# A change to a kernel

A Trainium2 kernel in raw Bass. Each change is traced through the code before it is run; then its result is given, and at the end why.

## The inputs

From the reference program:

~~~python
D_MODEL = 2048
BATCH = 1
SEQ = 256
DEPTH = 2
N_META = 16
GRID_W = 64
EPS = 1e-6
NA_HEADS = 8
NA_DIM = 128
NA_WIDTH = NA_HEADS * NA_DIM
WIN_H = 8
WIN_W = 16
NA_QB = 16
NA_KSPAN = NA_QB + WIN_W
ML_HEADS = 4
ML_QK = 128
ML_V = 256
ML_QK_WIDTH = ML_HEADS * ML_QK
ML_WIDTH = ML_HEADS * ML_V
ML_CHUNK = 64
MIX_WIDTH = NA_WIDTH + ML_WIDTH
EVEN_SIZES = (NA_WIDTH, NA_WIDTH, NA_WIDTH, ML_QK_WIDTH, ML_QK_WIDTH, ML_WIDTH, ML_WIDTH, 4 * ML_HEADS)
EVEN_IN = 3 * NA_WIDTH + 2 * ML_QK_WIDTH + 2 * ML_WIDTH + 4 * ML_HEADS
GLA_HEADS = 4
GLA_DK = 256
GLA_DV = 512
GLA_KW = GLA_HEADS * GLA_DK
GLA_VW = GLA_HEADS * GLA_DV
GLA_RANK = 16
GLA_TAU = 16.0
GLA_CHUNK = 64
ODD_SIZES = (GLA_KW, GLA_KW, GLA_VW, GLA_VW, GLA_RANK, GLA_RANK)
ODD_IN = 2 * GLA_KW + 2 * GLA_VW + 2 * GLA_RANK
D_FF = 5632
CONV_W = 3
N_EVEN = (DEPTH + 1) // 2
N_ODD = DEPTH // 2
kernel_name = 'hybrid_natten_mlstm_gla_encoder'
_drawn_inputs = setup_inputs
def setup_inputs(seed: int = 0) -> dict:
    key = jax.random.key(seed)
    ks = jax.random.split(key, 24)
    nrm = lambda kk, shape, scale: jax.random.normal(kk, shape, jnp.float32) * scale
    gain = lambda kk, shape: 1.0 + nrm(kk, shape, 0.02)
    f_bias = jnp.linspace(3.0, 6.0, ML_HEADS, dtype=jnp.float32)
    zeros_h = jnp.zeros((ML_HEADS,), jnp.float32)
    gate_offset = jnp.concatenate([zeros_h, f_bias, zeros_h, f_bias])
    return {
        'x': nrm(ks[0], (BATCH, SEQ, D_MODEL), 1.0),
        'meta_tokens': nrm(ks[1], (N_META, D_MODEL), 1.0),
        'norm_mix': gain(ks[2], (DEPTH, D_MODEL)),
        'norm_ffn': gain(ks[3], (DEPTH, D_MODEL)),
        'ab_w_in': nrm(ks[4], (N_EVEN, D_MODEL, EVEN_IN), D_MODEL ** -0.5),
        'ab_gate_bias': nrm(ks[5], (N_EVEN, 4 * ML_HEADS), 0.01) + gate_offset,
        'ab_q_gain': gain(ks[6], (N_EVEN, NA_DIM)),
        'ab_k_gain': gain(ks[7], (N_EVEN, NA_DIM)),
        'ab_rel_bias': nrm(ks[8], (N_EVEN, NA_HEADS, 2 * WIN_H - 1, 2 * WIN_W - 1), 0.02),
        'ab_ml_gain': gain(ks[9], (N_EVEN, ML_WIDTH)),
        'ab_w_out': nrm(ks[10], (N_EVEN, MIX_WIDTH, D_MODEL), MIX_WIDTH ** -0.5),
        'c_w_in': nrm(ks[11], (N_ODD, D_MODEL, ODD_IN), D_MODEL ** -0.5),
        'c_gate_up': nrm(ks[12], (N_ODD, 2, GLA_RANK, GLA_KW), GLA_RANK ** -0.5),
        'c_gate_bias': nrm(ks[13], (N_ODD, 2, GLA_KW), 0.1),
        'c_head_gain': gain(ks[14], (N_ODD, GLA_VW)),
        'c_w_out': nrm(ks[15], (N_ODD, GLA_VW, D_MODEL), GLA_VW ** -0.5),
        'ffn_w_up': nrm(ks[16], (DEPTH, D_MODEL, 2 * D_FF), D_MODEL ** -0.5),
        'ffn_conv_w': nrm(ks[17], (DEPTH, CONV_W, 2 * D_FF), CONV_W ** -0.5),
        'ffn_conv_b': nrm(ks[18], (DEPTH, 2 * D_FF), 0.01),
        'ffn_w_down': nrm(ks[19], (DEPTH, D_FF, D_MODEL), D_FF ** -0.5),
    }
def setup_inputs(seed=0):
    import zlib
    import numpy as np
    out = dict(_drawn_inputs(seed))
    spreads = {}
    factors = {'ab_q_gain': 8.0,
     'ab_k_gain': 8.0,
     'ab_rel_bias': 49.058,
     'ab_ml_gain': 5.2,
     'c_gate_bias': 2.868,
     'c_head_gain': 19.691,
     'ffn_conv_b': 5.145,
     'norm_ffn': 4.345}
    for name, (base, spread) in spreads.items():
        noise = np.random.default_rng([zlib.crc32(name.encode()), seed]).standard_normal(out[name].shape)
        drawn = base * np.exp(spread * noise) if base else spread * noise
        out[name] = __import__('jax').numpy.asarray(drawn.astype(out[name].dtype))
    for name, factor in factors.items():
        out[name] = (out[name] * factor).astype(out[name].dtype)
    return out
~~~

## The kernel

This version passes the check below. Parts that the changes do not touch are left out, as marked.

~~~python
import numpy as np
import concourse.bass as bass
from concourse import mybir
from contextlib import ExitStack
F32 = mybir.dt.float32
F32R = mybir.dt.float32r
BF16 = mybir.dt.bfloat16
U16 = mybir.dt.uint16
ALU = mybir.AluOpType
ACT = mybir.ActivationFunctionType
AX = mybir.AxisListType
P = 128
D = 2048
KT = D // P
SEQ, META = 256, 16
T = SEQ + META
Q0 = META - 2
# ... lines 18 to 20 left out
NA_HEADS, ML_HEADS, GLA_HEADS = 8, 4, 4
# ... lines 22 to 55 left out
def build(nc, x, meta_tokens, norm_mix, norm_ffn, ab_w_in, ab_gate_bias, ab_q_gain, ab_k_gain,
# ... lines 57 to 86 left out
    ffn(1, 80, Q0, META)
# ... lines 88 to 93 left out
    for g, before in zip(gemms[1:], gemms):
# ... lines 95 to 99 left out
    with ctx:
        place = {"at": 16512}
        def sb(name, shape, dt=F32, at=None):
            size = int(np.prod(shape[1:])) * (2 if dt in (BF16, U16) else 4)
            if at is None:
                at = place["at"]
                place["at"] = (at + size + 31) // 32 * 32
            assert at + size <= 229344, (name, at, size)
            return nc.alloc_sbuf_tensor_at(name, shape, dt, offset=at)
        h = sb("h", [P, KT, T])
        act_hi = sb("act_hi", [P, KT, 2, T // 2], F32R)
        act_lo = sb("act_lo", [P, KT, 2, T // 2], F32R)
        raw = sb("raw", [P, 4, 4 * 256])
        w_hi = sb("w_hi", [P, 4, 4 * 256], F32R)
# ... lines 114 to 119 stand in the diff
        lmask_at = place["at"] - KT * (GATES + LRS) * 4
        lmask = sb("lmask", [P, 7, P], BF16, at=lmask_at)
        tail_at = place["at"]
        tail = sb("tail", [P, T])
# ... lines 124 to 127 left out
        zone = place["at"]
        TB = T * 4
        GE = 48 * T + 3 * D
        proj_all = sb("proj_all", [P, GE + 8 * T], at=zone)
        proj = proj_all[:, 0:48 * T].rearrange("p (k t) -> p k t", t=T)
        v_tok = sb("v_tok", [P, 3, D], at=zone + 48 * TB)
        M = zone + 48 * TB + 3 * D * 4
        row_c = sb("row_c", [P, 2, T], at=M)
        row_f = sb("row_f", [ML_HEADS, 2, T], at=M + 2 * TB)
        row_l = sb("row_l", [ML_HEADS, 2, T], at=M + 4 * TB)
        row_b = sb("row_b", [ML_HEADS, 2, T], at=M + 6 * TB)
        row_m = sb("row_m", [ML_HEADS, 2, T], at=M + 8 * TB)
        ml_x = sb("ml_x", [P, 2, T], at=M + 2 * TB)
        ml_p = sb("ml_p", [P, 2, T], at=M + 4 * TB)
        ml_ptt = sb("ml_ptt", [P, 2, T], at=M + 6 * TB)
        ml_ptr = sb("ml_ptr", [P, T], F32R, at=M + 8 * TB)
        ml_raw = sb("ml_raw", [META, T], at=M + 17 * TB)
        vm_ml = sb("vm_ml", [META, 2, P], at=zone + 4 * TB)
        ml_sum = sb("ml_sum", [P, T], at=M + 9 * TB)
# ... lines 147 to 152 stand in the diff
        row_r = sb("row_r", [P, 2, T], F32R, at=zone + 2 * TB)
        strip = sb("strip", [P, 2, SW], at=M + 10 * TB)
        selrow = sb("selrow", [P, ML_HEADS, P], at=M + 10 * TB + 2 * SW * 4)
        cols = sb("cols", [P, 3, 2, 2, ML_HEADS], at=M + 10 * TB + 2 * SW * 4 + 2048)
        den = sb("den", [P, 8], at=M + 10 * TB + 2 * SW * 4 + 2048 + 192)
        y_ml = sb("y_ml", [P, 8, T], at=zone + 32 * TB)
        q_rev = sb("q_rev", [P, NA_HEADS, 2 * P], at=zone + 24 * TB)
        sq2 = sb("sq2", [P, 2, 2, T], at=M + 2 * TB)
        rt2 = sb("rt2", [P, 2, T], at=M + 10 * TB)
        na_s = sb("na_s", [P, 2, T], at=M + 6 * TB)
        na_p = sb("na_p", [P, 2, T], at=M + 8 * TB)
        pt = sb("pt", [P, 2, 2, T], at=zone + 40 * TB)
        bias = sb("bias", [P, 4, T], at=zone + 44 * TB)
        pt_r = sb("pt_r", [P, 2, T], F32R, at=M + 14 * TB)
        pt_raw = sb("pt_raw", [META, 2, T], at=M + 10 * TB)
        vm_na = sb("vm_na", [META, 2, P], at=M + 12 * TB)
        na_m = sb("na_m", [META, NA_HEADS, META], at=M + 16 * TB)
        na_mt = sb("na_mt", [META, NA_HEADS, META], at=M + 16 * TB + NA_HEADS * META * 4)
# ... lines 171 to 176 stand in the diff
        ge = sb("ge", [P, 2, 2, T], at=zone + 40 * TB)
        gl_e = proj_all[:, GE:GE + 8 * T].rearrange("p (s k j t) -> p s k j t", s=2, k=2, j=2)
        at_t = sb("at_t", [P, 2, 2, T], at=M + 8 * TB)
        at_m = sb("at_m", [P, 2, T], at=M + 12 * TB)
        at_r = sb("at_r", [P, T], F32R, at=M + 18 * TB)
        v_r = sb("v_r", [P, D], F32R, at=zone + 48 * TB)
# ... lines 183 to 189 left out
        kc = sb("kc", [P, 2, 2, T], at=M + 14 * TB)
        MT = max(PARTS)
        g_both = sb("g_both", [P, MT, 2, 2, T // 2], F32R, at=zone)
        g_hi, g_lo = g_both[:, :, 0, :, :], g_both[:, :, 1, :, :]
        acc = sb("acc", [P, 2, 2, T], at=zone + 2 * MT * TB)
        sg = sb("sg", [P, 2, T], at=zone + (2 * MT + 4) * TB)
        gp = sb("gp", [P, 2, T], at=zone + (2 * MT + 6) * TB)
        un = sb("un", [P, 2, 2, T], at=zone + (2 * MT + 8) * TB)
        sq = sb("sq", [P, KT, T], at=zone + 48 * TB)
        tok = sb("tok", [P, 2, D], at=zone)
        tok_m = sb("tok_m", [P, 2, P], at=zone + 16 * TB)
        meta_g = sb("meta_g", [P, KT, META], at=zone + 24 * TB)
        ssq = sb("ssq", [P, 3], at=zone + 25 * TB)
        squared = sb("squared", [P, 2, D], at=zone + 30 * TB)
        squared_m = sb("squared_m", [P, 2 * P], at=zone + 26 * TB)
        stage = sb("stage", [P, 9, P], at=M)
        ostage = sb("ostage", [P, 2, D], at=zone + 48 * TB)
        ostage_b = sb("ostage_b", [P, 256], at=zone + 48 * TB + 2 * D * 4)
        ps = ctx.enter_context(nc.psum_tensor("ps", [P, 8, 512], F32))
        pm = [ps[:, 4 + b, :] for b in range(4)]
        names = {}
        def S(name):
            if name not in names:
                names[name] = ctx.enter_context(nc.semaphore(name))
            return names[name]
        landed = [S(f"weights_landed{j}") for j in range(4)]
        all_sems = """const_done ones_done half_in hi_half split_half meta_done meta_hi meta_ready ssq_ready ssq_spread gain_in param_in conv_in tail_in c_tail_in meta_in gup_in hi_done split_done used bank_free u_ready conv_mid gates_done
            silu_done mid_done mid_split act_chain dve_chain pool_chain xT_done h_dve h_act par_done par_evac
            sq_ready sq_added ss_ready rt_ready rs_ready x_hi act_ready n_ready tail_high tail_split tail_done tail_evac
            vt_done vt_copied qk_sq qk_ss qk_rt qk_ready rq_rt bias_ready
            na_scores na_biased na_max na_exp na_norm na_ptdone na_ptcopied na_pv na_stored mask_done tail_added
# ... lines 221 to 227 stand in the diff
            S(n)
        def bcast(ap, n, at=1):
            dims = [list(v) for v in ap.ap]
            dims.insert(at, [0, n])
            return bass.AP(ap.tensor, ap.offset, dims)
        def parted(ap):
            dims = [list(v) for v in ap.ap]
            step, n = dims.pop()
            return bass.AP(ap.tensor, ap.offset, dims + [[step, 2], [2 * step, n // 2]])
        def strided(ap, dims):
            return bass.AP(ap.tensor, ap.offset, [list(ap.ap[0])] + dims)
# ... lines 239 to 254 left out
        def total_of(ap, l, right):
# ... lines 256 to 262 left out
            return bass.AP(v.tensor, v.offset, dims)
# ... lines 264 to 270 left out
        def woven(hd, j, t0, n, H):
# ... lines 272 to 274 left out
            return bass.AP(proj_all, x0, dims if H == 1 else dims + [[1, H]])
# ... lines 276 to 278 left out
            return proj[:, (2 * hd + e) if e < 2 else (8 + 2 * hd + e - 2), :]
        E_ML, E_NA = list(range(32, 40)), list(range(16, 24))
        GL_TICKS = 80
        GL_VT = {4 * (k + 1): (2 * k, 2 * k + 1) for k in range(8)}
# ... lines 283 to 290 stand in the diff
        def before(t, table):
            return sum((len(v) if isinstance(v, tuple) else 1) for q, v in table.items() if q < t)
        NORM_V = [V_MIX, V_FFN, V_MIX + KT, V_FFN + KT]
        NORM_READY = [0, 32, 48, 80]
# ... lines 295 to 308 left out
        MIX0, UNIT, PER_HEAD = 15, 3, 9
        WEIGH0 = MIX0 + 11
# ... lines 311 to 321 left out
        def at_tick(t, start, every, count):
            n = (t - start) // every
            return n if (t - start) % every == 0 and 0 <= n < count else None
# ... lines 325 to 336 left out
        def _(sp):
# ... lines 338 to 358 left out
            for p in range(KT // 2):
                c0, n = 2 * p * P, 2 * P
                sp.dma_start(tok[:, :, c0:c0 + n],
                             bass.AP(x.tensor, x.offset + c0, [[D, P], [P * D, 2], [1, n]])).then_inc(S(f"tok_in{p}"), 16)
# ... lines 363 to 367 left out
            for v, n in ((norm_ffn, 32), (ab_ml_gain, 8), (c_head_gain, 16), (ab_q_gain, 1), (ab_k_gain, 1), (c_gate_bias, 16)):
                sp.dma_start(stage[at:at + n, 8, :], bass.AP(v.tensor, v.offset, [[P, n], [1, P]])).then_inc(S("param_in"), 16)
# ... lines 370 to 386 left out
        def _(pool):
            chain = Chain(pool, S("pool_chain"))
            g_ = nc.gpsimd
# ... lines 390 to 394 left out
            g_.memset(v_r[:, 1024:2048].bitcast(F32), 0.0).then_inc(S("pads"), 1)
# ... lines 396 to 402 left out
            g_.memset(row_c[:, :, :], 0.0).then_inc(S("pads"), 1)
            chain.link(g_.memset(selrow[:, :, :], 0.0))
            chain.link(g_.affine_select(out=selrow[:, :, :], in_=selrow[:, :, :], compare_op=ALU.not_equal, fill=1.0, base=0,
                                        pattern=[[-1, ML_HEADS], [0, P]], channel_multiplier=1))
            g_.affine_select(out=selrow[:, :, :], in_=selrow[:, :, :], compare_op=ALU.not_equal, fill=1.0, base=-ROW_LO,
                             pattern=[[-1, ML_HEADS], [0, P]], channel_multiplier=1).then_inc(S("sel_done"), 1)
            pool.wait_ge(S("ml_cols"), 1)
            g_.memset(ml_ptr[:, :].bitcast(F32), 0.0).then_inc(S("pads"), 1)
            pool.wait_ge(S("pads"), 3)
            def v_low(n, v):
                pool.wait_ge(S("vt_copied"), n + 1)
                c = VT_COL[n]
                g_.tensor_tensor(v_r[32:32 + META, c:c + P], v[:, n % 2, :], v_r[0:META, c:c + P].bitcast(F32),
                                 ALU.subtract).then_inc(S("v_low"), 1)
                pool.wait_ge(S("v_low"), n + 1)
            for t in range(QK_FIRST):
                for n, _ in EVEN_VT.get(t - 1, ()):
                    v_low(n, vm_ml)
                hd = at_tick(t, WEIGH0 - 1, PER_HEAD, ML_HEADS)
                if hd is not None:
                    pool.wait_ge(S("ml_ptcopied"), 3 * hd + 3)
                    g_.tensor_tensor(ml_ptr[64:64 + META, :], ml_raw[:, :], ml_ptr[0:META, :].bitcast(F32),
                                     ALU.subtract).then_inc(S("ml_ptlow"), 1)
                    pool.wait_ge(S("ml_ptlow"), hd + 1)
                hd = at_tick(t, WEIGH0 + 1, PER_HEAD, ML_HEADS)
                if hd is not None:
# ... lines 429 to 434 stand in the diff
            chain.link(g_.memset(winmask[:, :], 0.0))
            for half_ in range(2):
                w = winmask[64 * half_:64 * half_ + 64, 0:GRID_W - WIN_W]
                chain.link(g_.affine_select(out=w, in_=w, compare_op=ALU.is_ge, fill=NEG,
# ... lines 439 to 441 left out
                chain.link(g_.affine_select(out=w, in_=w, compare_op=ALU.is_gt, fill=NEG,
                                            base=(GRID_W - 1) + WIN_W // 2 - WIN_W, pattern=[[-1, GRID_W - WIN_W]],
                                            channel_multiplier=-1))
            for b in range(4):
                chain.link(g_.memset(bias[:, b, 0:META], 0.0))
            def biased(n):
                pool.wait_ge(S(f"bias_in{n % 4}"), 32 * (n // 4 + 1))
                b = bias[:, n % 4, META:T].rearrange("p (r c) -> p r c", r=ROWS)
                g_.tensor_tensor(b, b, bcast(winmask[:, :], ROWS), ALU.add).then_inc(S("bias_ready"), 1)
# ... lines 451 to 453 left out
            for t in range(META0, EVEN_TICKS):
# ... lines 455 to 458 left out
                if t in WEIGH_AT:
# ... lines 460 to 463 left out
                    g_.tensor_tensor(pt_r[64:64 + META, hd % 2, :], pt_raw[:, hd % 2, :], pt_r[0:META, hd % 2, :].bitcast(F32),
                                     ALU.subtract).then_inc(S("na_ptlow"), 1)
# ... lines 466 to 469 left out
            g_.memset(v_r[:, :].bitcast(F32), 0.0).then_inc(S("pads"), 1)
            pool.wait_ge(S("tail_done"), 2)
            for l in range(7):
                H = LEVELS[l][1]
                m = lmask[:, l, :]
                for d in range(2):
                    hf = m.rearrange("p (g b) -> p g b", b=2 * H)[:, :, (0 if d else H):(H if d else 2 * H)]
                    lo = H if d else 0
                    chain.link(g_.memset(hf, 1.0))
                    chain.link(g_.affine_select(out=hf, in_=hf, compare_op=ALU.is_ge, fill=0.0, base=-lo,
                                                pattern=[[-2 * H, P // (2 * H)], [0, H]], channel_multiplier=1))
                    g_.affine_select(out=hf, in_=hf, compare_op=ALU.is_ge, fill=0.0, base=lo + H - 1,
                                     pattern=[[2 * H, P // (2 * H)], [0, H]],
                                     channel_multiplier=-1).then_inc(S("lmask_done"), 1)
            chain.link(g_.memset(qv_mask[:, 0:2], 1.0))
            g_.affine_select(out=qv_mask[:, 0:2], in_=qv_mask[:, 0:2], compare_op=ALU.is_ge, fill=0.0, base=META - 3,
                             pattern=[[0, 2]], channel_multiplier=-1)
            g_.tensor_scalar(qv_mask[:, 2:4], ident[0:META, META - 2:META], 2.0, None, ALU.mult)
            g_.tensor_copy(qv_mask[:, 4:5], ident[0:META, META - 1:META])
            g_.tensor_copy(qv_mask[:, 5:6], ident[0:META, META - 2:META - 1]).then_inc(S("qv_mask_done"), 1)
            for t in range(GL_TICKS):
                for n in GL_VT.get(t - 1, ()):
                    v_low(16 + n, vm)
                if t in AT_SPLIT:
                    hd = AT_SPLIT[t]
                    pool.wait_ge(S("gl_ah"), hd + 1)
# ... lines 496 to 501 stand in the diff
                pool.wait_ge(S("po_sq"), 4 + hd + 1)
                a, b = bc[:, 0, 2 * hd:2 * hd + 2, Q0:T], bc[:, 1, 2 * hd:2 * hd + 2, Q0:T]
                chain.link(g_.tensor_tensor(a, a, b, ALU.add))
                g_.tensor_tensor(a[:, 0, :], a[:, 0, :], a[:, 1, :], ALU.add).then_inc(S("po_sum"), 1)
        @block.scalar
        def _(act):
            chain = Chain(act, S("act_chain"))
            A = nc.scalar.activation
            act.dma_start(stage[0:32, 8, :], bass.AP(norm_mix.tensor, norm_mix.offset, [[P, 32], [1, P]])).then_inc(S("gain_in"), 16)
            act.dma_start(tok_m[:, :, :], bass.AP(meta_tokens.tensor, meta_tokens.offset, [[2 * P, P], [1, 2 * P]])).then_inc(S("meta_in"), 16)
            def load_tail(w, c0, n, o, arrived):
                act.dma_start(tail_w[:, :, o:o + n], bass.AP(w.tensor, w.offset + c0,
# ... lines 514 to 657 left out
            def vt_copy(n, b):
# ... lines 659 to 667 left out
                A(v_tok[:, 1:3, c:c + P], strided(pm[b], [[P, 2], [1, P]]), ACT.Copy).then_inc(S("vt_copied"), 1)
            def load_bias(n):
# ... lines 670 to 672 left out
                for rr in range(2):
# ... lines 674 to 676 left out
                    act.dma_start(dst, bass.AP(ab_rel_bias.tensor, off, [[1, GRID_W], [31, ROWS], [1, GRID_W]])).then_inc(S(f"bias_in{n % 4}"), 16)
            def even():
                M_ = ML_HEADS
                for t in range(EVEN_TICKS):
# ... lines 681 to 708 left out
                    hd = at_tick(t, CB0 + 1, 1, M_)
                    if hd is not None:
# ... lines 711 to 714 left out
                    u = at_tick(t, MIX0 + 4, UNIT, 3 * M_)
                    if u is not None:
                        t0, tn = TILES[u % 3]
                        act.wait_ge(S("ml_ptdone"), u + 1)
                        if u % 3 == 0 and u:
                            act.wait_ge(S("ml_pv"), u // 3)
# ... lines 721 to 727 left out
                        A(ml_ptt[:, :, t0:t0 + tn], strided(pm[3], [[P, 2], [1, tn]]), ACT.Copy).then_inc(S("ml_ptcopied"), 1)
                    hd = at_tick(t, WEIGH0 + 1, PER_HEAD, M_)
                    if hd is not None:
                        act.wait_ge(S("ml_pv"), hd + 1)
                        A(y_ml[:, 2 * hd:2 * hd + 2, :], ps[:, 4:6, 0:T], ACT.Copy).then_inc(S("ml_stored"), 1)
                        act.wait_ge(S("ml_stored"), hd + 1)
# ... lines 734 to 740 stand in the diff
                            act.wait_ge(S("ml_normed"), hd)
                        A(e_rr[:, :], pm[0][:, 0:T], ACT.Sqrt, bias=eps[:, 0:1], scale=1.0 / 256).then_inc(S("po_rt"), 1)
                    if t in SIGMOID:
                        hd = SIGMOID[t]
                        act.wait_ge(S("bank_free"), 2 + G["na_in"]["gr0"])
                        o_ = proj[:, 40 + 2 * hd:42 + 2 * hd, :]
                        A(o_, o_, ACT.Sigmoid).then_inc(S("po_gate"), 1)
                    u = at_tick(t, MIX0 + 1, UNIT, 3 * M_)
                    if u is not None:
# ... lines 750 to 758 left out
                    if t in QK_AT:
                        k = QK_AT[t]
                        if k == 0:
                            act.wait_ge(S("ml_used"), 3 * M_)
# ... lines 763 to 777 left out
                    if n is not None:
                        if n == 0:
                            act.wait_ge(S("ml_made"), 8)
# ... lines 781 to 824 left out
                    for k in Y_SPLIT.get(t, ()):
                        act.wait_ge(S("used"), 8 * (G["ml_out"]["it0"] - 1) + 5 + k // 4)
                        act.wait_ge(S("ml_made"), k + 1)
# ... lines 828 to 904 left out
            def gla():
                act.wait_ge(S("bank_free"), 2 + G["v_in"]["gr0"])
                for t in range(GL_TICKS):
                    for n in GL_VT.get(t - 1, ()):
                        vt_copy(16 + n, 2 + n % 2)
                    if t - 1 in WEIGH:
                        n = WEIGH[t - 1]
                        act.wait_ge(S("gl_pv"), n + 1)
                        A(o_tile(n)[:, Q0:T], pm[2 + n % 2][:, Q0:T], ACT.Copy).then_inc(S("gl_stored"), 1)
                    if t in AT_SPLIT:
# ... lines 915 to 920 left out
                        A(at_r[0:META, Q0:T], at_m[0:META, hd % 2, Q0:T], ACT.Copy)
                        A(at_r[32:32 + META, Q0:T], at_m[0:META, hd % 2, Q0:T], ACT.Copy).then_inc(S("gl_ah"), 1)
                    if t in SILU:
                        hd = SILU[t]
                        act.wait_ge(S("bank_free"), 2 + G["v_in"]["gr0"] + 8 + 2 * (hd + 1))
                        g4 = proj[:, 32 + 4 * hd:36 + 4 * hd, Q0:T]
                        A(g4, g4, ACT.Silu).then_inc(S("po_gate"), 1)
                    if t in SQUARE:
                        hd = SQUARE[t]
                        act.wait_ge(S("gl_stored"), 4 * hd + 4)
                        for j in range(2):
# ... lines 932 to 937 stand in the diff
                        A(bc[:, 0, 2 * hd, Q0:T], pm[2 + hd % 2][:, Q0:T], ACT.Sqrt, bias=eps[:, 1:2],
                          scale=1.0 / (512 * GLA_SCALE ** 2)).then_inc(S("po_rt"), 1)
                    if t in HEAD_AT:
                        hd = HEAD_AT.index(t)
# ... lines 942 to 956 left out
            def high(k):
                act.wait_ge(S("n_ready"), k + 1)
                act.wait_ge(S("used"), 8 * (G["gl_out0"]["it0"] - 1) + 5 + k // 4)
                A(act_hi[:, k, :, Q0 // 2:], parted(o_tile(k)[:, Q0:T]), ACT.Copy).then_inc(S("x_hi"), 1)
# ... lines 961 to 992 left out
        def _(dve):
# ... lines 994 to 996 left out
            V.memset(ones[:, :], 1.0).then_inc(S("ones_done"), 1)
# ... lines 998 to 1003 left out
            def lo(g, it, s):
                kc = g["ks"][s % g["gs"]]
                dve.wait_ge(S("hi_done"), (it + g["it0"]) * 8 + (s + 1))
                V.tensor_tensor(w_lo[:, s % 4, 0:kc * 256], raw[:, s % 4, 0:kc * 256],
                                w_hi[:, s % 4, 0:kc * 256].bitcast(F32), ALU.subtract).then_inc(S("split_done"), 1)
# ... lines 1009 to 1119 left out
            def norm_low(n, k):
                v0, base = NORM_V[n], NORM_READY[n]
                dve.wait_ge(S("x_hi"), base + k + 1)
                V.scalar_tensor_tensor(act_lo[:, k, :, :], parted(h[:, k, :]), vec[:, v0 + k:v0 + k + 1], act_hi[:, k, :, :].bitcast(F32),
                                       ALU.mult, ALU.subtract).then_inc(S("act_ready"), 1)
# ... lines 1125 to 1153 left out
            def norm_side(n):
                soon = n in SOON
                for t in range(5 if soon else 6):
# ... lines 1157 to 1163 left out
                    if t == 5 and n in (0, 2):
                        o, w = (0, GATES) if n == 0 else (GATES, LRS)
                        dve.wait_ge(S("tail_high"), n // 2 + 1)
                        V.tensor_tensor(tail_st[:, :, LRS:LRS + w], tail_w[:, :, o:o + w], tail_st[:, :, 0:w].bitcast(F32),
                                        ALU.subtract).then_inc(S("tail_split"), 1)
                    yield
                if n == 2:
                    dve.wait_ge(S("gup_high"), 1)
                    V.tensor_tensor(gup_r[LRS:2 * LRS, :, :], gup[0:LRS, :, :], gup_r[0:LRS, :, :].bitcast(F32),
                                    ALU.subtract).then_inc(S("gup_split"), 1)
# ... lines 1174 to 1177 left out
                if n in (0, 2):
# ... lines 1179 to 1187 left out
                    if n == 2:
                        dve.wait_ge(S("tail_rhigh"), 1)
                        V.tensor_tensor(tail_r[2 * LRS:3 * LRS, :], tail[0:LRS, :], tail_r[0:LRS, :].bitcast(F32),
                                        ALU.subtract).then_inc(S("tail_rsplit"), 1)
# ... lines 1192 to 1205 left out
            def mix_p(u):
# ... lines 1207 to 1220 left out
                if u >= 1:
                    dve.wait_ge(S("ml_ptdone"), u)
# ... lines 1223 to 1230 left out
            def meta_queries():
# ... lines 1232 to 1236 left out
                V.tensor_tensor(na_m[:, :, :], na_m[:, :, :], bcast(mx, META, 2), ALU.subtract).then_inc(S("nm_max"), 1)
# ... lines 1238 to 1254 left out
                link(V.reciprocal(c, col[:, 2 + n % 2:3 + n % 2]))
                V.tensor_scalar(na_p[:, n % 2, :], na_p[:, n % 2, :], c, None, ALU.mult).then_inc(S("na_norm"), 1)
            def low(hd):
                dve.wait_ge(S("x_hi"), 24 + hd + 1)
                V.tensor_tensor(act_lo[:, 8 + hd, :, :], parted(ntmp[:, hd % 4, :]), act_hi[:, 8 + hd, :, :].bitcast(F32),
                                ALU.subtract).then_inc(S("act_ready"), 1)
            def even():
                one = bass.AP(ones, 0, [[P, ML_HEADS], [0, T]])
                for t in range(EVEN_TICKS):
                    if t == 4:
                        dve.wait_ge(S("ml_ln"), 1)
                        dve.wait_ge(S("ml_forget"), 32)
                        dve.wait_ge(S("ml_input"), 32)
                        link(V.scalar_tensor_tensor(row_l[:, :, :], row_f[:, :, :], 0.0, row_l[:, :, :], ALU.min, ALU.subtract))
                        V.tensor_tensor_scan(turn(row_b, 0), one, turn(row_l, 0), 0.0, ALU.mult, ALU.add)
                        link(V.tensor_tensor_scan(turn(row_b, 1), one, turn(row_l, 1), 0.0, ALU.mult, ALU.add))
                        V.tensor_tensor(row_c[0:ML_HEADS, :, :], row_c[0:ML_HEADS, :, :], row_b[:, :, :], ALU.subtract).then_inc(S("ml_c"), 1)
                        dve.wait_ge(S("ml_c"), 1)
                    if t == 5:
                        V.tensor_tensor_scan(turn(row_m, 0), one, turn(row_c[0:ML_HEADS, :, :], 0), 0.0, ALU.mult, ALU.max)
                        link(V.tensor_tensor_scan(turn(row_m, 1), one, turn(row_c[0:ML_HEADS, :, :], 1), 0.0, ALU.mult, ALU.max))
                        link(V.scalar_tensor_tensor(row_l[:, :, :], row_b[:, :, :], -1.0, row_m[:, :, :], ALU.mult, ALU.subtract))
                        V.tensor_scalar(row_m[:, :, :], row_m[:, :, :], -1.0, None, ALU.mult).then_inc(S("ml_nm"), 1)
                    if t == 7:
                        dve.wait_ge(S("row_high"), 1)
                        V.tensor_tensor(row_r[ROW_LO:ROW_LO + ML_HEADS, :, :], row_c[0:ML_HEADS, :, :],
                                        row_r[0:ML_HEADS, :, :].bitcast(F32), ALU.subtract).then_inc(S("row_split"), 1)
                    if t == MIX0:
                        dve.wait_ge(S("ml_colc"), 1)
                        dve.wait_ge(S("mask_done"), 2)
                    u = at_tick(t, MIX0 + 2, UNIT, 3 * ML_HEADS)
                    if u is not None:
                        mix_p(u)
# ... lines 1288 to 1294 stand in the diff
                        for k in (2 * hd, 2 * hd + 1):
                            ins = V.scalar_tensor_tensor(y_ml[:, k, :], y_ml[:, k, :], vec[:, V_ML + k:V_ML + k + 1], e_rr[:, :],
                                                         ALU.mult, ALU.mult)
                        ins.then_inc(S("ml_normed"), 1)
                    if t in GATED:
                        hd = GATED[t]
                        dve.wait_ge(S("ml_normed"), hd + 1)
                        dve.wait_ge(S("po_gate"), hd + 1)
                        for k in (2 * hd, 2 * hd + 1):
                            V.tensor_tensor(y_ml[:, k, :], y_ml[:, k, :], proj[:, 40 + k, :], ALU.mult).then_inc(S("ml_made"), 1)
# ... lines 1305 to 1318 left out
                    for k in Y_SPLIT.get(t, ()):
                        dve.wait_ge(S("x_hi"), KT + k + 1)
                        V.tensor_tensor(act_lo[:, k, :, :], parted(y_ml[:, k, :]), act_hi[:, k, :, :].bitcast(F32),
                                        ALU.subtract).then_inc(S("act_ready"), 1)
# ... lines 1323 to 1325 left out
            def decays():
                for p in range(GLA_HEADS):
# ... lines 1328 to 1343 left out
                    V.scalar_tensor_tensor(b2, b2, 0.0, ge[:, :, :, :], ALU.min, ALU.subtract).then_inc(S("gu_min"), 1)
# ... lines 1345 to 1459 left out
            def make(k):
                hd = k // 4
                rr, o = bc[:, 0, 2 * hd, Q0:T], o_tile(k)[:, Q0:T]
                if k % 4 == 0:
                    dve.wait_ge(S("po_rt"), 4 + hd + 1)
                    dve.wait_ge(S("po_gate"), 4 + hd + 1)
                    link(V.reciprocal(rr, rr))
                link(V.scalar_tensor_tensor(o, o, vec[:, V_GLA + k:V_GLA + k + 1], rr, ALU.mult, ALU.mult))
                V.tensor_tensor(o, o, proj[:, 32 + k, Q0:T], ALU.mult).then_inc(S("n_ready"), 1)
            def low_gla(k):
                dve.wait_ge(S("x_hi"), 64 + k + 1)
                V.tensor_tensor(act_lo[:, k, :, Q0 // 2:], parted(o_tile(k)[:, Q0:T]), act_hi[:, k, :, Q0 // 2:].bitcast(F32),
                                ALU.subtract).then_inc(S("act_ready"), 1)
            def first_low(p):
                for k in (2 * p, 2 * p + 1):
                    dve.wait_ge(S("x_hi"), k + 1)
                    V.scalar_tensor_tensor(act_lo[:, k, :, META // 2:], parted(ps[:, PAIR_BANK[p] + k % 2, 0:SEQ]), vec[:, V_MIX + k:V_MIX + k + 1],
                                           act_hi[:, k, :, META // 2:].bitcast(F32), ALU.mult, ALU.subtract).then_inc(S("act_ready"), 1)
            def first_half(b):
                dve.wait_ge(S("hi_done" if b else "hi_half"), 1)
                c = 512 * b
                V.tensor_tensor(w_lo[:, 0, c:c + 512], raw[:, 0, c:c + 512], w_hi[:, 0, c:c + 512].bitcast(F32),
                                ALU.subtract).then_inc(S("split_done" if b else "split_half"), 1)
# ... lines 1483 to 1493 left out
            for p in range(KT // 2):
                if p:
                    first_low(p)
                if p == 0:
                    dve.wait_ge(S("meta_done"), 2)
                    dve.wait_ge(S("meta_hi"), 1)
                    V.tensor_tensor(act_lo[:, :, :, 0:META // 2], parted(meta_g[:, :, :]), act_hi[:, :, :, 0:META // 2].bitcast(F32),
                                    ALU.subtract).then_inc(S("meta_ready"), 1)
# ... lines 1502 to 1539 left out
        def _(pe):
            mm = nc.tensor.matmul
# ... lines 1542 to 1627 left out
            def norm_side(n):
# ... lines 1629 to 1636 left out
                mm(pm[0][:, 0:T], ones[:, :], sq[:, 0, :], start=True, stop=True).then_inc(S("ss_ready"), 1)
# ... lines 1638 to 1669 left out
            def even():
                gr = G["na_in"]["gr0"]
                for t in range(EVEN_TICKS):
# ... lines 1673 to 1695 left out
                    if u is not None:
# ... lines 1697 to 1702 left out
                        mm(pm[2][:, 0:T], proj[:, 24 + hd, t0:t0 + P], proj[:, 28 + hd, :], start=True, stop=True).then_inc(S("ml_scores"), 1)
                    hd = at_tick(t, WEIGH0, PER_HEAD, ML_HEADS)
                    if hd is not None:
                        pe.wait_ge(S("vt_copied"), 8 if hd else 4)
                        pe.wait_ge(S("ml_ptcopied"), 3 * hd + 3)
                        if hd == 0:
                            pe.wait_ge(S("ml_cbk"), ML_HEADS)
                        else:
                            pe.wait_ge(S("po_rt"), hd)
# ... lines 1712 to 1714 left out
                        ins.then_inc(S("ml_pv"), 1)
                    u = at_tick(t, MIX0 + 3, UNIT, 3 * ML_HEADS)
                    if u is not None:
                        tn = TILES[u % 3][1]
                        pe.wait_ge(S("ml_pn"), u + 1)
                        if u >= 1:
                            pe.wait_ge(S("ml_ptcopied"), u)
                        b = pm[3]
# ... lines 1723 to 1732 stand in the diff
                        if k:
                            pe.wait_ge(S("qk_rt"), k)
                        else:
                            pe.wait_ge(S("ml_ptcopied"), 3 * ML_HEADS)
                        mm(pm[2][:, 0:T], ones[:, :], sq2[:, k % 2, 1, :], start=True, stop=True)
                        for tt, (t0, tn) in enumerate(TILES):
                            x_ = sq2[:, k % 2, 0, t0:t0 + P]
                            c = k if tt == 0 else 8 + 2 * k + tt - 1
                            ins = mm(pm[3][:, c:c + 1], x_, ones[:, 0:1], start=True, stop=True)
                        ins.then_inc(S("qk_ss"), 1)
                    for n, b in EVEN_VT.get(t, ()):
# ... lines 1744 to 1747 left out
                        if n < 2:
                            pe.wait_ge(S("ml_cbk"), ML_HEADS)
                        elif n < 4:
                            pe.wait_ge(S("vt_copied"), n - 1)
                        elif n < 8:
                            pe.wait_ge(S("ml_stored"), 1)
                            pe.wait_ge(S("vt_copied"), n)
                        elif n < 10:
                            pe.wait_ge(S("po_rt"), ML_HEADS)
# ... lines 1757 to 1771 left out
                    if t in NA_AT:
# ... lines 1773 to 1779 left out
                        mm(pm[n % 2][:, 0:T], q_rev[:, hd, t0 - META:t0 - META + P], proj[:, 8 + hd, :], start=True, stop=True).then_inc(S("na_scores"), 1)
# ... lines 1781 to 1789 left out
                    if t in WEIGH_AT:
# ... lines 1791 to 1796 left out
                        pe.wait_ge(S("vt_copied"), sum(len(v) for q, v in EVEN_VT.items() if q < t))
# ... lines 1798 to 1818 left out
            def gram_woven(o, hd, i, t0, n):
                L = merged(hd, i)
                for j in range(2):
                    ins = mm(o, L[:, j, t0:t0 + n], woven(hd, j, t0, n, LEVELS[i - 1][1]), start=(j == 0), stop=(j == 1))
                return ins
            def gla():
                pe.wait_ge(S("bank_free"), 2 + G["v_in"]["gr0"])
                pe.wait_ge(S("gu_x"), GLA_HEADS)
                for t in range(GL_TICKS):
                    if t in UNIT_AT:
                        unit(UNIT_AT[t])
                    if t in GL_VT or t in WEIGH or t in SUMMED:
                        pe.wait_ge(S("vt_copied"), 16 + before(t, GL_VT))
                        pe.wait_ge(S("gl_stored"), before(t, WEIGH))
                        pe.wait_ge(S("po_rt"), ML_HEADS + before(t, SUMMED))
# ... lines 1834 to 1836 left out
                    if t in WEIGH:
# ... lines 1838 to 1840 left out
                        o, v0 = pm[2 + n % 2][:, Q0:T], n * P
                        weigh(o, v0, at_t[:, hd % 2, :, Q0:T], at_r[:, Q0:T],
                              (("gl_al", hd + 1), ("v_low", 16 + n + 1))).then_inc(S("gl_pv"), 1)
                    if t in SUMMED:
# ... lines 1845 to 1852 stand in the diff
                if u >= 2:
                    pe.wait_ge(S("gl_cp"), u - 1)
                if i == 0:
                    L, R = left_of(hd, "k"), left_of(hd, "q")
# ... lines 1857 to 1867 left out
                elif H == META:
                    for j in range(2):
                        mm(b[:, 0:T - QV0], km[:, META * j:META * j + P], rq[:, j, QV0:T], start=(j == 0), stop=(j == 1))
# ... lines 1871 to 1956 left out
~~~

## The check

Each version is built for the chip and then run in the instruction-level simulator with its race detector on. The run must end, and the outputs must be finite and agree with the reference within bounds. A version can fail by a data race, a semaphore race, a deadlock, NaN or inf, wrong values, a read of memory that it has not written, or a refusal by the build. The simulator fills memory that was never written with NaN and refuses most reads of bytes that still belong to an earlier tile. The race detector takes semaphore waits and drains, with what follows from them, as order. Queue order serves between TensorE's matmuls and transposes, except in the row-tile case below; on another engine it does not order a compute instruction's write after an earlier compute instruction's read, whatever the distance. It also counts as data races, when nothing orders them, two engines on one PSUM bank and 32-partition quadrant, reads included; two matmuls from different row tiles of one tiling mode into one bank and quadrant; and two Pool instructions in which different Q7 cores both read or both write the same 16 partitions, the cores being counted from each operand's start partition. A wait on an engine's compute instruction covers its earlier compute instructions. Most reads of SBUF or PSUM bytes last written under another tensor's name are refused, padding included.

## Change 1, to the kernel above

~~~diff
--- before.py
+++ after.py
@@ -114,6 +114,7 @@
         w_lo = sb("w_lo", [P, 4, 4 * 256], F32R)
         ident = sb("ident", [P, P])
         ones = sb("ones", [P, P])
+        ones_r = sb("ones_r", [P, P], F32R, at=place["at"] - P * 4)
         vec = sb("vec", [P, V_N])
         conv = sb("conv", [P, 2, 4, 2 * FT])
         tail_w = sb("tail_w", [P, KT, GATES + LRS])
@@ -147,6 +148,7 @@
         tail_st = sb("tail_st", [P, KT, 2 * LRS], F32R, at=M + 5 * TB)
         tail_t = sb("tail_t", [LRS, T], at=M + 9 * TB)
         e_sq = sb("e_sq", [P, 2, T], at=M)
+        e_parts = sb("e_parts", [P, 2, T], F32R, at=M)
         e_rr = sb("e_rr", [P, T], at=M + 16 * TB)
         SW = META + 2 * P + P + META
         sel_r = sb("sel_r", [P, ML_HEADS, P], F32R, at=zone)
@@ -171,6 +173,7 @@
         col = sb("col", [P, 64], at=M)
         winmask = sb("winmask", [P, GRID_W], at=M + 256)
         bc = sb("bc", [P, 2, 8, T], at=zone + 16 * TB)
+        bc_r = sb("bc_r", [P, 2, 8, T], F32R, at=zone + 16 * TB)
         gup = sb("gup", [P, 2, 8 * P], at=zone + 32 * TB)
         gup_r = sb("gup_r", [P, 2, 8 * P], F32R, at=zone + 64 * TB)
         tail_r = sb("tail_r", [P, T], F32R, at=M + 3 * TB)
@@ -221,7 +224,7 @@
             last_used last_added out_last sel_copied row_high row_split gup_high gup_split tail_rhigh tail_rsplit v_low ml_ptlow na_ptlow gl_ah gl_al
             nm_scores nm_max nm_exp nm_norm nm_ptdone nm_ptcopied
             pads ml_forget ml_input ml_c ml_cbk ml_ln ml_nm ml_en ml_cols ml_colc ml_cb ml_scores ml_x_done ml_w_done ml_pn ml_used
-            ml_ptdone ml_ptcopied ml_pv ml_stored ml_normed ml_made po_sq po_sum po_ss po_rt po_gate
+            ml_ptdone ml_ptcopied ml_pv ml_stored ml_normed ml_made po_sq po_sum po_high po_low po_ss po_rt po_gate
             gu_mm gu_x gu_neg gu_ln gu_min b_done gl_kc gl_km gl_up gl_g gl_cp gl_pv gl_stored
             lmask_done qv_mask_done out_done out_evac out_sent sel_done""".split()
         for n in all_sems:
@@ -283,8 +286,8 @@
         WEIGH = {21: 0, 22: 1, 23: 2, 25: 3, 33: 4, 34: 5, 35: 6, 36: 7, 45: 8, 46: 9, 47: 10, 48: 11,
                  56: 12, 57: 13, 58: 14, 59: 15}
         AT_SPLIT = {a + 2 * NL + 2: hd for hd, a in enumerate(HEAD_AT)}
-        SQUARE = {26: 0, 37: 1, 49: 2, 60: 3}
-        SUMMED = {t + 1: hd for t, hd in SQUARE.items()}
+        SQUARE = {27: 0, 37: 1, 49: 2, 60: 3}
+        SUMMED = {t + 2: hd for t, hd in SQUARE.items()}
         SILU = {42: 0, 48: 1, 56: 2, 64: 3}
         MAKE = {t0 + k: n0 + k for t0, n0 in ((44, 0), (50, 4), (57, 8), (65, 12)) for k in range(4)}
         HIGH = {61: range(0, 4), 62: range(4, 8), 66: (8, 9), 67: (10, 11), 69: (12, 13), 70: (14, 15)}
@@ -429,6 +432,11 @@
                     pool.wait_ge(S("po_sq"), hd + 1)
                     g_.tensor_tensor(e_sq[:, 0, :], e_sq[:, 0, :], e_sq[:, 1, :], ALU.add).then_inc(S("po_sum"), 1)
                     pool.wait_ge(S("po_sum"), hd + 1)
+                hd = at_tick(t, WEIGH0 + 2, PER_HEAD, ML_HEADS)
+                if hd is not None:
+                    pool.wait_ge(S("po_high"), hd + 1)
+                    g_.tensor_tensor(e_parts[:, 0, :], e_sq[:, 0, :], e_parts[:, 1, :].bitcast(F32), ALU.subtract).then_inc(S("po_low"), 1)
+                    pool.wait_ge(S("po_low"), hd + 1)
             pool.wait_ge(S("ml_made"), 8)
             g_.memset(v_r[:, 0:1024].bitcast(F32), 0.0)
             g_.memset(pt_r[:, :, :].bitcast(F32), 0.0).then_inc(S("pads"), 1)
@@ -496,6 +504,11 @@
                     g_.tensor_tensor(at_r[64:64 + META, Q0:T], at_m[0:META, hd % 2, Q0:T], at_r[0:META, Q0:T].bitcast(F32),
                                      ALU.subtract).then_inc(S("gl_al"), 1)
                     pool.wait_ge(S("gl_al"), hd + 1)
+                if t - 1 in SQUARE:
+                    hd = SQUARE[t - 1]
+                    pool.wait_ge(S("po_high"), 4 + hd + 1)
+                    g_.tensor_tensor(bc_r[:, 0, 2 * hd, Q0:T], bc[:, 0, 2 * hd, Q0:T], bc_r[:, 0, 2 * hd + 1, Q0:T].bitcast(F32),
+                                     ALU.subtract).then_inc(S("po_low"), 1)
                 if t not in SQUARE:
                     continue
                 hd = SQUARE[t]
@@ -734,7 +747,11 @@
                         if hd:
                             act.wait_ge(S("po_ss"), hd)
                         A(e_sq[:, :, :], y_ml[:, 2 * hd:2 * hd + 2, :], ACT.Square).then_inc(S("po_sq"), 1)
-                    hd = at_tick(t, WEIGH0 + 3, PER_HEAD, M_)
+                    hd = at_tick(t, WEIGH0 + 2, PER_HEAD, M_)
+                    if hd is not None:
+                        act.wait_ge(S("po_sum"), hd + 1)
+                        A(e_parts[:, 1, :], e_sq[:, 0, :], ACT.Copy).then_inc(S("po_high"), 1)
+                    hd = at_tick(t, WEIGH0 + 4, PER_HEAD, M_)
                     if hd is not None:
                         act.wait_ge(S("po_ss"), hd + 1)
                         if hd:
@@ -932,6 +949,10 @@
                             b = 2 * hd if j == 0 else 8 + 2 * hd
                             ins = A(bc[:, j, 2 * hd:2 * hd + 2, Q0:T], proj[:, b:b + 2, Q0:T], ACT.Square, scale=GLA_SCALE)
                         ins.then_inc(S("po_sq"), 1)
+                    if t - 1 in SQUARE:
+                        hd = SQUARE[t - 1]
+                        act.wait_ge(S("po_sum"), 4 + hd + 1)
+                        A(bc_r[:, 0, 2 * hd + 1, Q0:T], bc[:, 0, 2 * hd, Q0:T], ACT.Copy).then_inc(S("po_high"), 1)
                     if t - 1 in SUMMED:
                         hd = SUMMED[t - 1]
                         act.wait_ge(S("po_ss"), 4 + hd + 1)
@@ -1288,7 +1309,7 @@
                     u = at_tick(t, MIX0, UNIT, 3 * ML_HEADS)
                     if u is not None:
                         mix_x(u)
-                    hd = at_tick(t, WEIGH0 + 4, PER_HEAD, ML_HEADS)
+                    hd = at_tick(t, WEIGH0 + 5, PER_HEAD, ML_HEADS)
                     if hd is not None:
                         dve.wait_ge(S("po_rt"), hd + 1)
                         link(V.reciprocal(e_rr[:, :], e_rr[:, :]))
@@ -1723,10 +1744,11 @@
                         tr(b[0:META, 2 * P:2 * P + tn], ml_sum[0:tn, 0:META], ident[0:tn, 0:tn])
                         tr(b[:, 0:tn], ml_sum[0:tn, META:META + P], ident[0:tn, 0:tn])
                         tr(b[:, P:P + tn], ml_sum[0:tn, META + P:T], ident[0:tn, 0:tn]).then_inc(S("ml_ptdone"), 1)
-                    hd = at_tick(t, WEIGH0 + 2, PER_HEAD, ML_HEADS)
+                    hd = at_tick(t, WEIGH0 + 3, PER_HEAD, ML_HEADS)
                     if hd is not None:
-                        pe.wait_ge(S("po_sum"), hd + 1)
-                        mm(pm[0][:, 0:T], ones[:, :], e_sq[:, 0, :], start=True, stop=True).then_inc(S("po_ss"), 1)
+                        pe.wait_ge(S("po_low"), hd + 1)
+                        mm(pm[0][:, 0:T], ones_r[:, :], e_parts[:, 1, :], start=True, stop=False)
+                        mm(pm[0][:, 0:T], ones_r[:, :], e_parts[:, 0, :], start=False, stop=True).then_inc(S("po_ss"), 1)
                     if t - 1 in QK_AT:
                         k = QK_AT[t - 1]
                         pe.wait_ge(S("qk_sq"), k + 1)
@@ -1845,8 +1867,9 @@
                         squares(SUMMED[t])
                     yield
             def squares(hd):
-                pe.wait_ge(S("po_sum"), 4 + hd + 1)
-                mm(pm[2 + hd % 2][:, Q0:T], ones[:, :], bc[:, 0, 2 * hd, Q0:T], start=True, stop=True).then_inc(S("po_ss"), 1)
+                pe.wait_ge(S("po_low"), 4 + hd + 1)
+                mm(pm[2 + hd % 2][:, Q0:T], ones_r[:, :], bc_r[:, 0, 2 * hd + 1, Q0:T], start=True, stop=False)
+                mm(pm[2 + hd % 2][:, Q0:T], ones_r[:, :], bc_r[:, 0, 2 * hd, Q0:T], start=False, stop=True).then_inc(S("po_ss"), 1)
             def unit(u):
                 hd, i = units[u]
                 b = pm[u % 2]
~~~

### Trace

1. The hunks, in order.
- `ones_r`: new F32R name, at `place["at"] - P * 4`.
- `e_parts`: new F32R name [P, 2, T] at `M`, the address of `e_sq`.
- `bc_r`: new F32R name at `zone + 16 * TB`, the address of `bc`.
- New semaphores `po_high`, `po_low`.
- `SQUARE` key 26 becomes 27; `SUMMED` moves to `t + 2`.
- Pool, even phase: subtract into `e_parts[:, 0]` at `WEIGH0 + 2`.
- Pool, GLA: subtract into `bc_r[:, 0, 2*hd]` one tick after SQUARE.
- ACT, even phase: copy into `e_parts[:, 1]` at `WEIGH0 + 2`; Sqrt moves to `WEIGH0 + 4`.
- ACT, GLA: copy into `bc_r[:, 0, 2*hd+1]`.
- DVE: reciprocal of `e_rr` moves to `WEIGH0 + 5`.
- PE, even phase: two matmuls into `pm[0]` with `ones_r` at `WEIGH0 + 3`.
- PE `squares`: two matmuls into `pm[2 + hd % 2]` with `ones_r`.

2. Address of `ones_r`. `ones` is [128, 128] fp32, 512 bytes per partition, so `place["at"]` moves 512 past its start. `P * 4 = 512`, so `ones_r` starts exactly at `ones`. An explicit `at` leaves `place` alone, so `vec` and later tensors keep their addresses. All three new names overlay existing bytes, and no space is added.

3. Who writes `ones_r` under that name? The printed writer of those bytes is DVE's `V.memset(ones[:, :], 1.0).then_inc(S("ones_done"), 1)`, under the name `ones`. The name `ones_r` is new, so unchanged lines cannot contain it. In the diff it appears in the allocation and in four `mm` calls, each time as the stationary operand, which is a read. The pattern `sel_r`, `row_r`, `gup_r` has its own writers (`sel_copied`, `row_high`, `gup_high`); this change adds none for `ones_r`. The check refuses most reads of bytes last written under another tensor's name. The first read is `mm(pm[0][:, 0:T], ones_r[:, :], e_parts[:, 1, :], start=True, stop=False)` for hd = 0 at t = `WEIGH0 + 3` = 15 + 11 + 3 = 29. Those bytes were last written as `ones`, so that read is refused on every schedule that reaches it.

4. Does anything fail before t = 29 on PE? Names in `e_parts` and `e_sq`, head 0:
- t = 27, ACT Square writes `e_sq[:, 0:2]` and `po_sq` becomes 1.
- Pool waits for `po_sq` ≥ 1, reads both halves as `e_sq`, writes `e_sq[:, 0]`, and `po_sum` becomes 1.
- t = 28, ACT waits for `po_sum` ≥ 1, reads `e_sq[:, 0]` and writes `e_parts[:, 1]`. That wait also covers Pool's read of `e_sq[:, 1]`, the same bytes.
- Pool waits for `po_high` ≥ 1, reads `e_sq[:, 0]` (last written as `e_sq`) and `e_parts[:, 1]` (written as `e_parts`), and writes `e_parts[:, 0]` in place. All operands start at partition 0, so each Q7 core keeps its own 16 partitions.
- PE waits for `po_low` ≥ 1 and reads both halves as `e_parts`.

Each of these reads matches its writer's name. For hd = 1 to 3, Square rewrites both halves as `e_sq` after `act.wait_ge(S("po_ss"), hd)`. `po_ss` is attached to the second matmul, and the Trainium skill (PSUM — Partial Sum Buffer) states that matmuls start and complete in program order, so it covers the first matmul as well.

5. Can the moved ticks deadlock? Head ticks are 26 + 9·hd, giving 26, 35, 44 and 53.
- Head 0: PE `ml_pv` at 26, ACT store and Square at 27, high at 28, Pool low at 28, PE sum at 29, Sqrt at 30 (`po_rt` = 1), DVE reciprocal at 31.
- PE's weigh for hd = 1 at 35 waits for `po_rt` ≥ 1, given at 30.
- Sqrt for hd = 1 at 39 waits for `ml_normed` ≥ 1, given at 31.
- Head 3: sum at 56, Sqrt at 57, norm at 58.
- ACT at 28 waits only on Pool's tick-27 add. Pool at 28 first runs `v_low` for whatever entries `EVEN_VT.get(27)` holds, and each `v_low` waits on `vt_copied`; the position of the even `vt_copy` call in ACT's tick is left out.
- Pool's loop ends at `QK_FIRST` and has to include t = 55. Its value and the tables `GATED` and `EVEN_VT` are left out.

The printed waits all point to earlier or equal ticks and form no cycle.

6. Bank `pm[0]` in the even phase. ACT copies `ps[:, 4:6]` (`pm[0]`, `pm[1]`) at 27 with `ml_stored`, waits on it, then runs Square. The chain `po_sq` → `po_sum` → `po_high` → `po_low` therefore orders PE's write at 29 after that read. The group is one `start=True` matmul followed by one accumulating matmul on 272 columns, under the 512 limit. Between the two there is no other matmul. PE's next weigh into `ps[:, 4:6]` waits for `po_rt`, after the Sqrt read. For n = 4 to 7 the `EVEN_VT` transposes wait on `ml_stored` and `vt_copied`; their banks and ticks are left out, so their overlap with the later sum is not traced.

7. Operand legality. ACT Copy into an F32R tensor and a Pool subtract into F32R with a `.bitcast(F32)` input are SBUF-only, so Pool touches no PSUM. Both matmul operands are F32R with 128 partitions. Whether the builder objects to an F32R operand never written as F32R is not visible in the printed lines, and the Trainium skill does not say.

8. GLA phase, reached only after step 3's read. SQUARE is 27, 37, 49, 60; high and low run at 28, 38, 50, 61; SUMMED is 29, 39, 51, 62; Sqrt runs at 30, 40, 52, 63.
- `po_high` and `po_low` stand at 4 after the even phase, so `4 + hd + 1` gives 5 to 8, matching one increment per head.
- ACT writes `bc_r[:, 0, 2*hd+1]` after `po_sum`, which follows Pool's last read of `a[:, 1]`.
- Sqrt rewrites `bc[:, 0, 2*hd]` after `po_ss`, so `make` reads it under the name `bc`.
- PE's bank guard `po_rt ≥ 4 + before(t, SUMMED)`: at t = 33 it needs 5, given at 30; at 45 it needs 6, given at 40; at 56 it needs 7, given at 52.
- `MAKE` starts at 44, 50, 57 and 65, each after its Sqrt.
- These matmuls also read `ones_r`, which still has no writer.

9. Weighing. The split of the squares into high and low parts is ordered by `po_sum`, `po_high`, `po_low` and `po_ss`, with matching counts and names. A deadlock from the left-out tick tables is possible but not shown, and a build refusal over F32R cannot be read from the printed code. The certain fault is the read of `ones_r`, whose bytes were written only as `ones`. The run is expected to stop at the head-0 sum-of-squares matmul at tick 29 of the even phase, with a refused read of another tensor's bytes.

Verdict before the run: it reads memory that it has not written, or goes out of bounds (chance of passing: 6 in 100).

### Result

The version read memory that it had not written, or went out of bounds.

~~~text
RuntimeError: Attempt to read data for sbuf tensor ones_r_57 (id: 14) accessed memory that's potentially conflicting with
  - ones_56 (line 108, 
~~~

## Trying a fix

Step 3 of the trace found this: the message's `ones_r_57` is the second name laid over the 512 bytes that only the `V.memset(ones[:, :], 1.0)` fills, and `ones_56` is that owner; the message is cut after line 108. The repair tried here supplies an F32R view under the written name, since fp32 matmuls still read `ones`.

~~~diff
--- before.py
+++ after.py
@@ -115,5 +115,5 @@
         ident = sb("ident", [P, P])
         ones = sb("ones", [P, P])
-        ones_r = sb("ones_r", [P, P], F32R, at=place["at"] - P * 4)
+        ones_r = ones[:, :].bitcast(F32R)
         vec = sb("vec", [P, V_N])
         conv = sb("conv", [P, 2, 4, 2 * FT])
~~~

All four new matmuls now read the bytes as `ones`, the name the memset wrote, and every fp32 reader of `ones` keeps its owner. Space and semaphore counts stay as they were. The main risk is the build: it may refuse an F32R operand whose only writer is an fp32 memset, although `v_r` is padded by such memsets. A second fault in the left-out ticks or in the GLA phase, never reached before, is also possible. Chance of passing: 66 in 100.

The patched version failed with a data race.

~~~text
RaceCondition: Serialization hazard (Pool instruction with Q7 core 2 writing SBUF partitions 32-47 then Pool instruction with Q7 core 0 writing SBUF partitions 32-47): the earlier instruction is Pool instruction #145 and engine Pool is only synchronized with Pool instructions through #144 when the current instruction issues; two Q7 cores both reading, or both writing, the same 16 SBUF partitions at the same time can corrupt data and hang the Pool engine (seen on trn2 hardware). Make the Pool engine wait for the earlier instruction's completion before it issues the current one.
Earlier instruction:
I-2174 :  PL TensorTensor wait:S[po_high]>=5 out=[dt.float32r@bc_r_107_set+14:[[4352, 128], [1, 258]]] in=[dt.float32@bc_106_set+14:[[4352, 128], [1, 258]], dt.float32@bc_r_107_set+286:[[4352, 128], [1, 258]]] op=AluOpType.subtract  update:S[po_low]++1
Current instruction:
[cut]
~~~

### A second try, on top of the first

The first fault is gone: the even phase ran with `ones_r` as a view of `ones`, and a fault that it hid now shows. The message names the Pool subtract that waits for `po_high` ≥ 5, the GLA low part of head 0 at tick 28. It writes all partitions, so core 2 writes 32-47. The current instruction is cut. It is likely `v_low` at tick 29, since `GL_VT` has key 28: it writes `v_r[32:32 + META, ...]`, where core 0 is counted from partition 32. Its wait on `vt_copied` does not follow `po_low`, because PE sums only at 29 and ACT roots at 30. The even-phase subtract and both `v_low` and `AT_SPLIT` wait for themselves; this new one alone does not. A wait right behind it covers whichever Pool instruction follows, for all four heads.

~~~diff
--- before.py
+++ after.py
@@ -510,4 +510,5 @@
                     g_.tensor_tensor(bc_r[:, 0, 2 * hd, Q0:T], bc[:, 0, 2 * hd, Q0:T], bc_r[:, 0, 2 * hd + 1, Q0:T].bitcast(F32),
                                      ALU.subtract).then_inc(S("po_low"), 1)
+                    pool.wait_ge(S("po_low"), 4 + hd + 1)
                 if t not in SQUARE:
                     continue
~~~

Four even heads and the GLA heads give `po_low` counts 5 to 8, so `4 + hd + 1` is reached by the subtract just issued and cannot deadlock by itself. The sum at `SQUARE` is already followed by the wait on `po_high`, which comes after `po_sum`. What remains is a left-out `AT_SPLIT` tick between those two, or a numeric or later hazard not yet reached; both look less likely than a pass. Chance of passing: 86 in 100.

The patched version passed the check.

The run confirms that both faults are gone: the name `ones` for the bytes, and a wait behind Pool's GLA subtract. It does not confirm the chip, since the patched version was not run on one. The wait cures the second fault and keeps the whole change; Pool gives up running on past its own subtract. "this new one alone does not" is false: Pool's GLA add into `po_sum` has no wait of its own either. The `v_low` of tick 29 was inferred.

## Why change 1 failed

The deciding rule comes from the check's description: most reads of SBUF or PSUM bytes last written under another tensor's name are refused. Before the change these bytes had one name, so writer and readers agreed. By the code they already held the memset's 1.0, so only the checker objects; no chip run shows this (not run).

The second fault has its own rule, also from the check: two Pool instructions race when different Q7 cores both read or both write the same 16 partitions, the cores being counted from each operand's start partition. Pool's queue order does not separate them; a wait on the earlier instruction's completion does. The Trainium skill (GPSIMD Engine Reference) gives the reason: each core starts its share of the next instruction as soon as its own share of this one is done. Before the change, the only GLA instructions of this chain on Pool were the adds that end in `po_sum`. The head-0 add ran at tick 26, and `v_low` at tick 29 came after ACT's Sqrt of tick 28, which waited for PE's sum and so for that add. The new subtract at tick 28 has no such chain behind it, because PE's sum moved to tick 29.

The trace in hindsight. Step 3 decided the first fault, on step 2's address sum. One line of step 5 is false: at tick 28 ACT does not wait only on Pool's add, since `at_tick(t, MIX0 + 4, UNIT, 3 * M_)` gives u = 3 there and ACT also waits for `ml_ptdone` ≥ 4 and `ml_pv` ≥ 1; this did not affect the verdict. Steps 5 and 6 rested on left-out lines (`QK_FIRST`, `GATED`, `EVEN_VT`, the place of `vt_copy`) and said so. The results settle step 7's doubt: the build accepted `ones_r` without any writer under that name, and then as an F32R view of the fp32 `ones`. The patched version keeps the moved ticks and passes, so step 9's possible deadlock does not occur there.

The trace named no second fault. Step 4 checked the partitions of each Q7 core for the even-phase subtract, but step 8 did not check Pool against Pool in the GLA phase, and its list of ordered accesses left the new subtract with nothing behind it on Pool. The first try's run reached that subtract and reported the race. The even-phase subtract in the same change already had its wait, so the missing one could be found by setting the two hunks side by side.

To carry over. When a change adds a second tensor name with `at=` over existing bytes to get another dtype such as F32R, check for each read that the last write to those bytes before it is under the name that the read uses. A constant written once by a memset under the old name, as `ones` is here, can be read through a `.bitcast` view of a single allocation. When a change adds a Pool instruction, check it against the Pool instructions before and after it: where different Q7 cores, counted from each operand's start partition, both read or both write the same 16 partitions, the later one needs a wait that covers the completion of the earlier one, its own or one that it follows from, or an explicit drain between them.
